# Two-layer modulated block: gated FFNs around a mixer, split-precision matmuls

A Trainium2 kernel in Tile, and a series of changes to it. Each change is traced through the code, then its result is given.

The residual stream `x` lies in SBUF as eight feature blocks of 512 tokens (the mixer copies it to `xd` in DRAM), and each layer runs a gated FFN, a mixer and, by the weight plan, a second gated FFN. `Weights` streams chunks of eight 128x128 blocks from HBM in the order of `weight_plan`, and the scalar engine and the vector or Pool engine split each chunk into `hi` and `lo`, in `split` with two slots per tag. `mm3` multiplies weight and activation halves in three products that accumulate in one PSUM bank. The first FFN starts under `manual_schedule` in pool `p0`, where `first_norm` yields one normalised block at a time to `group`; later work also uses pools opened after `p0` has closed. The framework derives waits from reads and writes of tiles and hands a slot on once its earlier tile is released.

## The inputs

The reference program's inputs, by name, type and shape:

~~~text
x: float32 [1, 256, 1024]
c: float32 [1, 1024]
ctx: float32 [1, 256, 1024]
c_ctx: float32 [1024]
w_mod: float32 [2, 1024, 9216]
b_mod: float32 [2, 9216]
norm_ffn1: float32 [2, 1024]
ffn1_w13: float32 [2, 1024, 5632]
ffn1_w2: float32 [2, 2816, 1024]
norm_mix: float32 [2, 1024]
w_in: float32 [2, 1024, 3600]
hg_lower_bounds: float32 [2, 2, 256]
hg_norm: float32 [2, 256]
na_rpb: float32 [2, 4, 15, 31]
na_norm: float32 [2, 256]
ssm_conv_w: float32 [2, 5, 1024]
ssm_conv_b: float32 [2, 1024]
ssm_a_log: float32 [2, 2, 8]
ssm_dt_bias: float32 [2, 2, 8]
ssm_d: float32 [2, 8]
ssm_norm: float32 [2, 512]
w_out: float32 [2, 1024, 1024]
norm_ffn2: float32 [2, 1024]
ffn2_w13: float32 [2, 1024, 5632]
ffn2_w2: float32 [2, 2816, 1024]
final_norm: float32 [1024]
~~~

## The kernel

This version passes the check below. Parts that the changes do not touch are left out, as marked.

~~~python
import contextlib
import numpy as np
import concourse.bass as bass
import concourse.tile as tile
from concourse import mybir
F32 = mybir.dt.float32
F32R = mybir.dt.float32r
I32 = mybir.dt.int32
BF16 = mybir.dt.bfloat16
AF = mybir.ActivationFunctionType
ALU = mybir.AluOpType
AX = mybir.AxisListType
D = 1024
P = 128
KT = D // P
CTX = 256
T = 512
DFF = 2816
NF = DFF // P
DEPTH = 2
EPS = 1e-6
TINY = 1e-20
NEG = -1e30
CB = 8
NMOD = 2
HOLD = 10
HOLD0 = 5
WARM = (8, 4, 6, 6)
NW0 = 8
NORM_PRIO = 200
NGW = 10
TAGS = {"V": 1, "V2": 1, "ga": 1, "T": 1, "kS": 1, "gs": 2, "h2": 6, "mx": 4, "qk": 4, "n2": 4, "cv": 1, "bc": 4, "xf": 2,
        "bt": 1, "gm": 4, "ew": 2, "cb": 1, "s2": 3}
FPARTS = [range(0, NF // 2), range(NF // 2, NF)]
C_Q, C_FF, C_FB, C_I, C_G = 0, 256, 512, 768, 1024
C_QA, C_KA, C_VA = 1280, 1536, 1792
C_Z, C_XBC, C_DT = 2048, 2560, 3584
C_XS, C_B, C_C = C_XBC, C_XBC + 512, C_XBC + 768
_PAR = [("n1", 8), ("nm", 8), ("n2", 8), ("bmod", 72), ("cw", 40), ("cb", 8), ("hgn", 2),
        ("nan", 2), ("ssn", 4), ("alog", 16), ("dtb", 16), ("dsk", 8), ("lbr", 8), ("wdt", 128),
        ("fin", 8)]
PAR = {}
# ... lines 43 to 46 left out
NPAR = _o
MASKED = [1, 2, 4, 8, 16, 32]
CON = {"id": (0, 128), "U": (128, 256), "L": (256, 384), "SL": (384, 512), "SU": (512, 640)}
# ... lines 50 to 54 left out
NCON = _o + 2
def constants():
    c = np.zeros((P, NCON), np.float32)
    i = np.arange(P)
    a, b = i[:, None], i[None, :]
    c[:, 0:128] = a == b
    c[:, 128:256] = b >= a
    c[:, 256:384] = b <= a
    c[:, 384:512] = a > b
    c[:, 512:640] = a < b
    s, t = (i % 64)[:, None], np.arange(64)[None, :]
    for h in MASKED:
        lo, hi = CON["m%d" % h]
        c[:, lo:hi] = (s // (2 * h) == t // (2 * h)) & (s // h != t // h)
    lo, hi = CON["ind"]
    c[:, lo] = i < 64
    c[:, lo + 1] = i >= 64
    return c
def weight_plan(layer):
    plan, twice = [], []
    def align():
        plan.extend([None] * (-len(plan) % CB))
    def use_twice(blocks):
        align()
        n = len(plan) // CB
        plan.extend(blocks)
        align()
        twice.extend(range(n, len(plan) // CB))
    def ffn(w13, w2, passes, lat_only):
        for fs in FPARTS:
            rest = list(fs)
            if fs is FPARTS[0]:
                group, rest = rest[:2], rest[2:]
                blocks = [(w13, k, c, P) for k in range(KT) for f in group for c in (f * P, DFF + f * P)]
                plan.extend(blocks * passes)
            for f in rest:
                for c in (f * P, DFF + f * P):
                    plan.extend((w13, k, c, P) for k in range(KT))
            tail = [] if lat_only or fs is not FPARTS[-1] else TAIL_F
            for d in range(KT):
                if d not in tail:
                    plan.extend((w2, f, d * P, P) for f in fs)
            if tail:
                use_twice([(w2, f, d * P, P) for d in tail for f in fs])
        align()
    def feat(c):
        plan.extend(("w_in", k, c, P) for k in range(KT))
    def tok(c):
        for k in range(KT):
            plan.extend(("w_in", k, c + j, P) for j in (0, P))
    last = layer == DEPTH - 1
    ffn("ffn1_w13", "ffn1_w2", 1 if layer == 0 else 2, False)
    for step in MIX_ORDER[layer]:
        if step[0] in ("feats", "feats1"):
# ... lines 109 to 117 left out
    for d in range(4, KT):
        if last or d not in TAIL_D:
            plan.extend(("w_out", k, d * P, P) for k in range(KT))
    if not last:
        use_twice([("w_out", k, d * P, P) for d in TAIL_D for k in range(KT)])
    ffn("ffn2_w13", "ffn2_w2", 1 if last else 2, last)
    return plan, twice
WOUT_K = [(0, 2, 3, 1), (4, 5, 6, 7)]
WOUT_B = "dmne"
TAIL_D = [6, 7]
TAIL_F = [5, 6, 7]
MIX_ORDER = [
# ... lines 130 to 136 left out
MIX_ORDER = [MIX_ORDER, MIX_ORDER]
def host_layout(inp):
    g = {k: np.asarray(v) for k, v in inp.items()}
    out = {}
    out["xt"] = np.ascontiguousarray(
        np.concatenate([g["ctx"][0], g["x"][0]], 0).T.reshape(KT, P, T).transpose(1, 0, 2))
    cs = np.stack([g["c"][0], g["c_ctx"]], 0)
    out["ct"] = np.ascontiguousarray(cs.T.reshape(KT, P, 2).transpose(1, 0, 2))
    w0 = g["w_mod"][0][:, :D].reshape(KT, P, KT, P)
    out["wm0"] = np.ascontiguousarray(w0.transpose(2, 1, 0, 3))
    out["cs"] = np.ascontiguousarray(np.broadcast_to(cs.reshape(1, 2 * D), (P, 2 * D)))
    out["con"] = constants()
    par = np.zeros((DEPTH, P, NPAR), np.float32)
    def put(l, name, a):
        lo, hi = PAR[name]
        par[l, :, lo:hi] = a
    def cols(v):
        return v.reshape(-1, P).T
    for l in range(DEPTH):
        put(l, "n1", cols(g["norm_ffn1"][l]))
        put(l, "nm", cols(g["norm_mix"][l]))
        put(l, "n2", cols(g["norm_ffn2"][l]))
        put(l, "bmod", cols(g["b_mod"][l]))
        put(l, "cw", g["ssm_conv_w"][l].reshape(5, 8, P).transpose(2, 1, 0).reshape(P, 40))
        put(l, "cb", cols(g["ssm_conv_b"][l]))
        put(l, "hgn", cols(g["hg_norm"][l]))
        put(l, "nan", cols(g["na_norm"][l]))
        put(l, "ssn", cols(g["ssm_norm"][l]))
        put(l, "alog", g["ssm_a_log"][l].reshape(1, 16))
        put(l, "dtb", g["ssm_dt_bias"][l].reshape(1, 16))
        put(l, "dsk", g["ssm_d"][l].reshape(1, 8))
        put(l, "lbr", g["hg_lower_bounds"].reshape(4, 2, P).transpose(2, 0, 1).reshape(P, 8))
        put(l, "wdt", g["w_in"][l][:, C_DT:C_DT + 16].reshape(KT, P, 16).transpose(1, 0, 2).reshape(P, 128))
        put(l, "fin", cols(g["final_norm"]))
    out["par"] = par
    out["wmod"] = np.ascontiguousarray(g["w_mod"].transpose(0, 2, 1).reshape(DEPTH, 72, P, D))
    blocks = []
    for l in range(DEPTH):
        for b in weight_plan(l)[0]:
            if b is None:
                blocks.append(np.zeros((P, P), np.float32))
            else:
                name, k, c, n = b
                blocks.append(g[name][l][k * P:(k + 1) * P, c:c + n])
    w = np.stack(blocks, 0)
    out["wst"] = np.ascontiguousarray(
        w.reshape(-1, CB, P, P).transpose(0, 2, 1, 3).reshape(-1, P, CB * P))
    col = np.arange(64)
    c0 = np.clip(col - 8, 0, 48)
    inside = (col[None, :] >= c0[:, None]) & (col[None, :] < c0[:, None] + 16)
    dc = np.clip(col[None, :] - col[:, None], -15, 15) + 15
    r = np.arange(4)
    dr = r[None, :] - r[:, None] + 7
    b = g["na_rpb"][:, :, dr[:, None, :, None], dc[None, :, None, :]]
    b = np.where(inside[None, None, None, :, None, :], b, np.float32(NEG)).astype(np.float32)
    b = b.reshape(DEPTH, 4, 2, P, 256).transpose(0, 3, 2, 1, 4)
    out["bias"] = np.ascontiguousarray(b.reshape(DEPTH, P, 2 * 4 * 256))
    return out
class Weights:
    def __init__(self, b):
        self.b = b
        self.n = 0
        self.loads, self.raws = 0, []
        self.splits, self.parts = 0, []
        self.hold = 0
        self.at = 0
# ... lines 203 to 209 left out
    def load(self):
        b = self.b
        r = b.pw.tile([P, CB * P], F32, tag="raw", name="raw%d" % self.loads, bufs=3)
        b.nc.sync.dma_start(out=r, in_=b.io["wst"][self.loads])
        self.loads += 1
        self.raws.append(r)
    def split(self):
        b, nc = self.b, self.b.nc
        if not self.raws:
            self.load()
        r = self.raws.pop(0)
        hi = b.pw.tile([P, CB * P], F32R, tag="hi", name=b.nm("hi"), bufs=2)
        lo = b.pw.tile([P, CB * P], F32R, tag="lo", name=b.nm("lo"), bufs=2)
        nc.scalar.copy(hi, r)
        e = nc.gpsimd if self.splits < 4 else nc.vector
        ins = e.tensor_tensor(out=lo, in0=r, in1=hi.bitcast(F32), op=ALU.subtract)
        self.splits += 1
        self.parts.append((hi, lo))
        if self.hold:
            self.hold -= 1
        else:
            b.do_mod(NMOD, ins)
    def align(self):
        self.n += -self.n % CB
    def take(self, tiles):
        b, nc = self.b, self.b.nc
        out = []
        self.align()
        assert not self.parts
        for pairs in tiles:
            if not self.raws:
                self.load()
            r = self.raws.pop(0)
            self.n += CB
            for j, (hi, lo) in enumerate(pairs):
                s = slice(j * 512, j * 512 + 512)
                nc.scalar.copy(hi, r[:, s])
                nc.vector.tensor_tensor(out=lo, in0=r[:, s], in1=hi.bitcast(F32), op=ALU.subtract)
                out += [(hi[:, q * P:q * P + P], lo[:, q * P:q * P + P]) for q in range(4)]
        return out
    def next(self, n=1):
        b, nc = self.b, self.b.nc
        i = self.n
        hb = CB
        j = i % hb
        if j == 0:
            if not self.parts:
                self.split()
            self.hi, self.lo = self.parts.pop(0)
        if j == self.at:
            c = i // hb + 1
            if not self.parts and c < self.chunks and c not in self.twice:
                self.split()
        assert j + n <= hb, (i, n)
        self.n += n
        s = slice(j * P, (j + n) * P)
        return self.hi[:, s], self.lo[:, s]
class Build:
    def __init__(self, tc, io, out, stop=None, dbg=None):
        self.tc, self.nc, self.io, self.out = tc, tc.nc, io, out
        self.stop, self.dbg = stop, dbg
        self.uid = 0
    def nm(self, s):
        self.uid += 1
        import sys as _s
        f = _s._getframe(1)
        if f.f_code.co_name in ("t2","t4","t8","small","psm","psd","<lambda>"): f = f.f_back
        return "%s_%s%d_%d" % (s, f.f_code.co_name, f.f_lineno, self.uid)
    def psd(self, tag="d"):
        return self.ps.tile([P, 512], F32, tag=tag, name=self.nm("psd"), bufs=2)
    def psm(self, tag="m"):
        return self.ps.tile([P, 512], F32, tag=tag, name=self.nm("psm"), bufs=2)
    def run(self):
        tc, nc = self.tc, self.nc
        with tc.tile_pool(name="keep", bufs=1) as keep, \
                tc.tile_pool(name="pw", bufs=1) as pw, \
                tc.tile_pool(name="ph", bufs=1) as ph, \
                tc.tile_pool(name="ps", bufs=1, space=bass.MemoryType.PSUM) as ps, \
                tc.tile_pool(name="dram", bufs=1, space=bass.MemoryType.DRAM) as dram:
            self.xd = dram.tile([P, KT, T], F32, name="xd")
# ... lines 290 to 296 left out
    def setup(self):
        nc, keep = self.nc, self.keep
        self.x = keep.tile([P, KT, T], F32, name="x")
        self.con = keep.tile([P, NCON], F32, name="con")
        self.par = [keep.tile([P, NPAR], F32, name="par%d" % l) for l in range(DEPTH)]
        self.ct = keep.tile([P, KT, 2], F32, name="ct")
        nc.scalar.dma_start(out=self.ct, in_=self.io["ct"])
        nc.scalar.activation(self.ct, self.ct, AF.Silu)
        self.ones = keep.tile([P, P], F32, name="ones")
        nc.gpsimd.memset(self.ones, 1.0)
        self.slr = keep.tile([P, P], F32R, name="slr")
        self.sur = keep.tile([P, P], F32R, name="sur")
        self.mod = [keep.tile([P, 72, 2], F32, name="mod%d" % l) for l in range(DEPTH)]
        self.modq = []
    def c(self, name):
        lo, hi = CON[name]
        return self.con[:, lo:hi]
    def p(self, l, name, j=None):
        lo, hi = PAR[name]
        if j is None:
            return self.par[l][:, lo:hi]
        return self.par[l][:, lo + j:lo + j + 1]
    def first_loads(self):
        nc = self.nc
        self.wm0 = {}
        nc.sync.dma_start(out=self.con[:, :P], in_=self.io["con"][:, :P])
        for k in range(0, KT, 2):
            nc.sync.dma_start(out=self.x[:, k:k + 2], in_=self.io["xt"][:, k:k + 2])
        nc.sync.dma_start(out=self.par[0], in_=self.io["par"][0])
        for d in range(KT):
            self.load_mod(d)
            if d % 2 == 0:
                self.w.load()
        self.z = self.pm.tile([P, 512], BF16, name="z", tag="z")
        nc.vector.memset(self.z, 0.0)
        self.warm(WARM[0])
        self.csb = self.pm.tile([P, 2, D], F32, name=self.nm("csb"), tag="csb")
        csb = []
        for i, tag in enumerate("ddee"):
            v, h = i // 2, i % 2
            ps = self.psm(tag)
            for k in range(4):
                nc.tensor.matmul(ps[:, k * P:k * P + P], self.ct[:, h * 4 + k, v:v + 1].to_broadcast([P, P]),
                                 self.c("id"), start=True, stop=True)
            csb.append((self.csb[:, v, h * 512:h * 512 + 512], ps))
        self.start_ssq()
        for d in range(KT):
            o = self.ssq if d == 0 else self.ph.tile([P, T], F32, name=self.nm("sq"), tag="h", bufs=16)
            nc.scalar.activation(o, self.x[:, d], AF.Square)
            if d:
                nc.vector.tensor_tensor(out=self.ssq, in0=self.ssq, in1=o, op=ALU.add)
            if d % 2:
                nc.scalar.copy(*csb[d // 2])
        self.warm(WARM[1])
    def warm(self, n):
        for _ in range(n):
            self.nc.tensor.matmul(self.psm("e"), self.z[:, :P], self.z, start=True, stop=True)
    def load_c(self):
        nc = self.nc
        self.csb = self.pm.tile([P, 2, D], F32, name=self.nm("csb"), tag="csb")
        nc.scalar.dma_start(out=self.csb.rearrange("p a b -> p (a b)"), in_=self.io["cs"])
        nc.scalar.activation(self.csb, self.csb, AF.Silu)
    def queue_mod(self, l, ms, hold=None):
        self.w.hold = HOLD if hold is None else hold
        for m in ms:
            for j in range(m * 8, m * 8 + 8):
                self.modq.extend((l, j, v) for v in range(2))
    def do_mod(self, n, ins=None):
        nc = self.nc
        for _ in range(min(n, len(self.modq))):
            l, j, v = self.modq.pop(0)
            if v == 0:
                self.wm = self.pm.tile([P, D], F32, name=self.nm("wm"), tag="wm", bufs=3)
                nc.sync.dma_start(out=self.wm, in_=self.io["wmod"][l, j])
            with contextlib.nullcontext() if ins is None else self.tc.issue_after(getattr(ins, "ins", ins)):
                self.mod_row(l, j, v, self.wm)
    def flush_mod(self):
        self.do_mod(len(self.modq))
    def first_done(self):
        nc = self.nc
        nc.sync.dma_start(out=self.con[:, P:], in_=self.io["con"][:, P:])
        nc.sync.dma_start(out=self.par[1], in_=self.io["par"][1])
        self.lower_bounds()
        self.load_c()
        self.queue_mod(0, [2, 3, 4, 5, 6, 7, 8], HOLD0)
    def load_mod(self, d):
        nc = self.nc
        ws = self.pm.tile([P, KT, P], F32, name=self.nm("ws"), tag="ws", bufs=NW0)
        wc = self.pm.tile([P, D], F32, name=self.nm("wc"), tag="wc", bufs=NW0)
        nc.sync.dma_start(out=ws, in_=self.io["wm0"][d])
        nc.sync.dma_start(out=wc, in_=self.io["wmod"][0, KT + d])
        self.wm0[d] = ws, wc
    def first_shift(self, d):
        nc = self.nc
        ps = self.psm("n")
        for k in range(KT):
            nc.tensor.matmul(ps[:, :2], self.wm0[d][0][:, k], self.ct[:, k], start=k == 0, stop=k == KT - 1)
        nc.scalar.activation(self.mod[0][:, d], ps[:, :2], AF.Identity, bias=self.p(0, "bmod", d))
    def mod_row(self, l, j, v, w):
        junk = self.pm.tile([P, D], BF16, name=self.nm("junk"), tag="junk", bufs=1)
        self.nc.vector.tensor_tensor_reduce(
            junk, w, self.csb[:, v], 1.0, self.p(l, "bmod", j),
            ALU.mult, ALU.add, accum_out=self.mod[l][:, j, v:v + 1])
    def start_ssq(self):
        self.ssq = self.keep.tile([P, T], F32, name=self.nm("ssq"), tag="ssq")
    def add_square(self, d, lo, hi):
        nc = self.nc
        for a in range(lo, hi, CTX):
            x, o = self.x[:, d, a:a + CTX], self.ssq[:, a:a + CTX]
            if d == 0:
                nc.scalar.activation(o, x, AF.Square)
                continue
            s = self.keep.tile([P, CTX], F32, name=self.nm("sq"), tag="sq", bufs=1)
            nc.scalar.activation(s, x, AF.Square)
            nc.vector.tensor_tensor(out=o, in0=o, in1=s, op=ALU.add)
    def residual(self, d, lo, hi, ps, gate, square):
        nc, ins = self.nc, None
        for a, b, v in ((0, CTX, 1), (CTX, T, 0)):
            a, b = max(a, lo), min(b, hi)
            if a >= b:
                continue
            ins = nc.vector.scalar_tensor_tensor(
                out=self.x[:, d, a:b], in0=ps[:, a:b], scalar=gate[:, d, v:v + 1],
                in1=self.x[:, d, a:b], op0=ALU.mult, op1=ALU.add)
        if square and lo < hi:
            self.add_square(d, lo, hi)
        return ins
    def rsqrt(self, src, n, scale):
        nc = self.nc
        big = self.keep.tile([P, 4, 16], F32, name=self.nm("nw"), tag="nw", bufs=2)
# ... lines 427 to 436 left out
        return y
    def bcast_rstd(self, lo, hi, ahead=None):
        nc = self.nc
        nt = (hi - lo) // P
        pa = self.psm()
        for j in range(nt):
            nc.tensor.matmul(pa[:, j:j + 1], self.ssq[:, lo + j * P:lo + (j + 1) * P], self.ones[:, 0:1],
                             start=True, stop=True)
        if ahead:
            ahead()
        y = self.rsqrt(pa[:, :nt], nt, 1.0 / D)
        pb = self.psm()
        for j in range(nt):
            nc.tensor.matmul(pb[:, j * P:(j + 1) * P], y[:, j:j + 1].to_broadcast([P, P]), self.c("id"),
                             start=True, stop=True)
        return pb
    def first_norm(self, l, a, sh, gains):
        nc = self.nc
        def half(d, v):
            self.mod_row(0, KT + d, v, self.wm0[d][1])
        def ahead():
            self.first_shift(0)
            self.warm(WARM[2])
        r = self.bcast_rstd(0, T, ahead)
        self.warm(WARM[3])
        self.w.at = 4
        self.w.split()
        half(0, 0)
        half(0, 1)
        for d in range(KT):
            h, xr = self.hh[d], self.pm.tile([P, T], F32, name=self.nm("xr"), tag="xr", bufs=2)
            nc.vector.tensor_tensor(out=xr, in0=self.x[:, d], in1=r, op=ALU.mult)
            gains(d, 1)
            for lo, v in ((0, 1), (CTX, 0)):
                s = slice(lo, lo + CTX)
                nc.scalar.activation(xr[:, s], xr[:, s], AF.Identity, bias=sh[:, d, v:v + 1],
                                     scale=a[:, d, v:v + 1])
            nc.scalar.copy(h, xr)
            if d + 1 < KT:
                self.first_shift(d + 1)
                half(d + 1, 0)
            nc.vector.tensor_tensor(out=self.hl[d], in0=xr, in1=h.bitcast(F32), op=ALU.subtract)
            if d + 1 < KT:
                half(d + 1, 1)
            yield
        self.w.at = 0
    def norm(self, l, gain, m, halves):
        nc = self.nc
        a = self.keep.tile([P, KT, 2], F32, name=self.nm("na"), tag="nrm_a", bufs=2)
        sh = self.mod[l][:, m * 8:m * 8 + 8, :]
        sc = self.mod[l][:, m * 8 + 8:m * 8 + 16, :]
        start = l == 0 and m == 0
        def gains(d, n):
            nc.vector.scalar_tensor_tensor(
                out=a[:, d:d + n], in0=sc[:, d:d + n], scalar=1.0,
                in1=self.p(l, gain)[:, d:d + n].unsqueeze(2).to_broadcast([P, n, 2]),
                op0=ALU.add, op1=ALU.mult)
        def part(d, lo, hi, r):
            v = 1 if lo < CTX else 0
            t = self.keep.tile([P, 256], F32, name=self.nm("nt"), tag="nt", bufs=2)
            nc.vector.scalar_tensor_tensor(
                out=t, in0=self.x[:, d, lo:hi], scalar=a[:, d, v:v + 1], in1=r[:, :hi - lo],
                op0=ALU.mult, op1=ALU.mult)
            nc.scalar.activation(self.hh[d][:, lo:hi], t, AF.Identity, bias=sh[:, d, v:v + 1])
            nc.vector.scalar_tensor_tensor(
                out=self.hl[d][:, lo:hi], in0=t, scalar=sh[:, d, v:v + 1],
                in1=self.hh[d][:, lo:hi].bitcast(F32), op0=ALU.add, op1=ALU.subtract)
        h = [self.ph.tile([P, T], F32R, name=self.nm("h"), tag="h", bufs=16) for _ in range(2 * KT)]
        self.hh, self.hl = h[::2], h[1::2]
        if start:
            return self.first_norm(l, a, sh, gains)
        gains(0, KT)
        for lo, hi in halves:
            with self.tc.high_priority(offset=NORM_PRIO) if lo == 0 else contextlib.nullcontext():
                r = self.bcast_rstd(lo, hi)
                for d in range(KT):
                    part(d, lo, hi, r)
    def mm3(self, ps, wh, wl, xh, xl, start, stop):
        mm = self.nc.tensor.matmul
        mm(ps, wh, xh, start=start, stop=False)
        mm(ps, wh, xl, start=False, stop=False)
        mm(ps, wl, xh, start=False, stop=stop)
    def dense(self, ps, ws, xh, xl, parts):
        n = len(xh)
        for k in range(n):
            wh, wl = ws() if callable(ws) else ws[k]
            for lo, hi in parts:
                self.mm3(ps[:, lo:hi], wh, wl, xh[k][:, lo:hi], xl[k][:, lo:hi], k == 0, k == n - 1)
    def feat(self, parts=((0, T),), tag="d"):
        ps = self.psd(tag)
        self.dense(ps, self.w.next, self.hh, self.hl, parts)
        return ps
    def group(self, passes, banks="ddee", los=(0, 0, 0, 0), ahead=None):
        ps = [self.psd(t) for t in banks]
        for lo, hi in passes:
            for k in range(KT):
                if ahead:
                    next(ahead)
                for q, o in zip(ps, los):
                    wh, wl = self.w.next()
                    s = slice(max(lo, o), hi)
                    if s.start < hi:
                        self.mm3(q[:, s], wh, wl, self.hh[k][:, s], self.hl[k][:, s], k == 0, k == KT - 1)
        return ps
    def held(self, n):
        out = []
        for _ in range(n):
            w = [self.pm.tile([P, 2, 512], F32R, name=self.nm("gw"), tag="gw", bufs=NGW) for _ in range(2)]
            out.append([(w[0][:, j], w[1][:, j]) for j in range(2)])
        return out
    def tokens(self, tts):
        banks = [self.psd() for _ in range(len(tts) // 2)]
        ps = {t: banks[i // 2][:, i % 2 * 256:i % 2 * 256 + 256] for i, t in enumerate(tts)}
        for k in range(KT):
            wh, wl = self.w.next(2)
            for i, t in enumerate(tts):
                s = slice(t * P, (t + 1) * P)
                self.mm3(ps[t], self.hh[k][:, s], self.hl[k][:, s], wh, wl, k == 0 and i % 2 == 0,
                         k == KT - 1 and i % 2 == 1)
        return ps
    def ffn(self, l, m, lat_only, first):
        nc, tc = self.nc, self.tc
        gate = self.keep.tile([P, KT, 2], F32, name=self.nm("gate"), tag="gate", bufs=2)
        head = None
        if l == 0 and m == 0:
            with tc.tile_pool(name="p0", bufs=1) as self.pm, tc.manual_schedule():
                ahead = first()
                head = self.group([(0, T)], ahead=ahead)
        with tc.tile_pool(name=self.nm("pg"), bufs=1) as pg, \
                tc.tile_pool(name=self.nm("pm"), bufs=1) as self.pm:
            if head:
                self.first_done()
            else:
                first()
                head = self.group([(CTX, T)] if lat_only else [(0, CTX), (CTX, T)])
            for i, fs in enumerate(FPARTS):
                self.ffn_part(l, m, lat_only, pg, fs, gate, i == 0, i == len(FPARTS) - 1, head)
            self.flush_mod()
    def ffn_part(self, l, m, lat_only, pg, fs, gate, first, last, head):
        nc = self.nc
        lo, hi = (CTX, T) if lat_only else (0, T)
        both = [(0, CTX), (CTX, T)]
        n = len(fs)
        gh, gl = [], []
        for f in range(n):
            if head:
                pu, pgt = head.pop(0), head.pop(0)
            else:
                pu = self.feat([(lo, hi)])
                pgt = self.feat([(lo, hi)], "e")
            s = pg.tile([P, T], F32, name=self.nm("silu"), tag="silu", bufs=2)
            nc.scalar.activation(s[:, lo:hi], pgt[:, lo:hi], AF.Silu)
            nc.vector.tensor_tensor(out=s[:, lo:hi], in0=s[:, lo:hi], in1=pu[:, lo:hi], op=ALU.mult)
            a = pg.tile([P, T], F32R, name=self.nm("gh"), tag="g", bufs=2 * n)
            b = pg.tile([P, T], F32R, name=self.nm("gl"), tag="g", bufs=2 * n)
            nc.scalar.copy(a[:, lo:hi], s[:, lo:hi])
            ins = nc.vector.tensor_tensor(out=b[:, lo:hi], in0=s[:, lo:hi], in1=a[:, lo:hi].bitcast(F32),
                                          op=ALU.subtract)
            gh.append(a)
            gl.append(b)
        if first:
            gm = m + 2
            nc.vector.tensor_scalar(out=gate, in0=self.mod[l][:, gm * 8:gm * 8 + 8, :], scalar1=0.5,
                                    scalar2=None, op0=ALU.mult)
        if last:
            self.start_ssq()
        def acc(d, parts, tag, ws=self.w.next):
            ps = self.psd(tag)
            self.dense(ps, ws, gh, gl, parts)
            for a, b in parts:
                self.residual(d, a, b, ps, gate, last)
        for d in range(KT):
            if last and not lat_only and d in TAIL_F:
                continue
            acc(d, [(lo, hi)], "de"[d % 2])
        if last:
            if not lat_only:
                ws = self.w.take(self.held(-(-len(TAIL_F) * n // CB)))
                for part, tag in zip(both, "de"):
                    for i, d in enumerate(TAIL_F):
                        acc(d, [part], tag, ws[i * n:])
            self.w.align()
    def tt(self, tag, shape, dt=F32):
        return self.px.tile(shape, dt, tag=tag, name=self.nm(tag), bufs=TAGS[tag])
    def small(self, shape, tag, bufs=2, dt=F32):
        return self.px.tile(shape, dt, tag=tag, name=self.nm(tag), bufs=bufs)
    def split(self, mk, lo, hi, src, scale=None):
        nc = self.nc
        a, b = mk(), mk()
        if scale is None:
            nc.scalar.copy(a[:, lo:hi], src)
            nc.vector.tensor_tensor(out=b[:, lo:hi], in0=src, in1=a[:, lo:hi].bitcast(F32), op=ALU.subtract)
        else:
            nc.scalar.activation(a[:, lo:hi], src, AF.Copy, scale=scale)
            nc.vector.scalar_tensor_tensor(out=b[:, lo:hi], in0=src, scalar=scale,
                                           in1=a[:, lo:hi].bitcast(F32), op0=ALU.mult, op1=ALU.subtract)
        return a, b
    def lower_bounds(self):
        nc = self.nc
        nc.vector.tensor_copy(self.slr, self.c("SL"))
        nc.vector.tensor_copy(self.sur, self.c("SU"))
        u = self.p(0, "lbr").rearrange("p (d l f) -> p d l f", d=2, l=2)
        k = self.keep.tile([P, 6, 4], F32, name="lbk")
        mx, e, sm = k[:, 0], k[:, 1:3], k[:, 3]
        v = lambda a: a.rearrange("p (d f) -> p d f", d=2)
        nc.vector.tensor_tensor(out=v(mx), in0=u[:, :, 0], in1=u[:, :, 1], op=ALU.max)
        for l in range(2):
            nc.vector.tensor_tensor(out=v(e[:, l]), in0=u[:, :, l], in1=v(mx), op=ALU.subtract)
        nc.scalar.activation(e, e, AF.Exp)
        nc.vector.tensor_tensor(out=sm, in0=e[:, 0], in1=e[:, 1], op=ALU.add)
        nc.vector.reciprocal(sm, sm)
        for l in range(2):
            nc.vector.tensor_tensor(out=e[:, l], in0=e[:, l], in1=sm, op=ALU.mult)
        self.lb = self.keep.tile([P, 2, 4], F32, name="lb")
        self.oml = self.keep.tile([P, 2, 4], F32, name="oml")
        nc.vector.tensor_tensor(out=self.lb[:, 0], in0=e[:, 0], in1=e[:, 0], op=ALU.subtract)
        nc.vector.tensor_tensor(out=mx, in0=e[:, 0], in1=e[:, 1], op=ALU.add)
        nc.vector.tensor_tensor(out=self.lb[:, 1], in0=mx, in1=e[:, 0], op=ALU.subtract)
        nc.vector.tensor_scalar(out=self.oml, in0=self.lb, scalar1=-1.0, scalar2=1.0, op0=ALU.mult, op1=ALU.add)
    def pump(self, n=None):
        while self.active and (n is None or n > 0):
            ran = False
            for g in list(self.active):
                if n is not None and n <= 0:
                    return
                cond = self.active[g]
                if cond is not None and not cond():
                    continue
                try:
                    self.active[g] = next(g)
                except StopIteration:
                    del self.active[g]
                ran = True
                if n is not None:
                    n -= 1
            if not ran:
                return
    def mixer(self, l, last):
# ... lines 675 to 677 left out
        self.tts = [2, 3] if last else [0, 1, 2, 3]
        self.mx = {}
        self.have = set()
        self.gs, self.qk, self.xf, self.bc = {}, {}, {}, {}
        self.active = {}
        with tc.tile_pool(name=self.nm("px"), bufs=1) as self.px:
            self.nc.sync.dma_start(out=self.xd, in_=self.x)
            self.xt4, self.ys4 = self.x[:, 0:4], self.x[:, 4:8]
            lat_only = (C_Q, C_G, C_QA, C_C)
            for step in MIX_ORDER[l]:
                if step[0] in ("feat", "feats", "feats1"):
                    cs = step[1:]
                    lo = [self.lo if any(b <= c < b + 256 for b in lat_only) else 0 for c in cs]
                    if len(cs) == 1:
                        pss = [self.feat([(lo[0], T)])]
                    elif step[0] == "feats1":
                        pss = self.group([(0, T)], "ddmm", lo)
                    else:
                        pss = self.group([(0, CTX), (CTX, T)], los=lo)
                    for c, lo, ps in zip(cs, lo, pss):
                        self.feature(c, lo, ps)
                elif step[0] == "tok":
# ... lines 700 to 720 left out
    def held_last(self):
        g = [[self.tt(t, [P, 512], F32R) for t in ("n2", "bc")] for _ in range(4)]
        return [g[:2], g[2:]]
    def feature(self, c, lo, ps):
        if C_XBC <= c < C_DT:
            self.conv((c - C_XBC) // P, ps, lo)
        elif C_QA <= c < C_VA:
            self.na_in((c - C_QA) // P, ps, lo)
        else:
            self.hg_in(c, ps, lo)
    def rows(self, t, off, dims, r=None):
        a = t if r is None else t[r]
        a = a[(slice(None),) + (0,) * (len(a.shape) - 2)]
        return bass.AP(tensor=a.tensor, offset=a.offset + off, ap=[list(a.ap[0])] + [list(d) for d in dims])
    def v_in(self, j, ps):
        nc = self.nc
        if j == 0:
            self.V = self.tt("V", [P, 4, 512])
        for t in range(0, 4, 2):
            nc.scalar.copy(self.V[:, t:t + 2, j * 256:j * 256 + 256], self.pair(ps[t]))
        if j == 0:
            self.V2 = self.tt("V2", [P, 4, 256])
            nc.scalar.dma_start(out=self.V2[64:128], in_=self.V[0:64, :, 0:256])
            nc.scalar.dma_start(out=self.V2[0:64], in_=self.V[64:128, :, 0:256])
    def pair(self, a):
        return bass.AP(tensor=a.tensor, offset=a.offset, ap=[list(a.ap[0]), [256, 2], [1, 256]])
# ... lines 747 to 773 left out
    def hg(self, p):
# ... lines 775 to 830 left out
        U = [self.psm(), self.psm()]
# ... lines 832 to 839 left out
        S = self.tt("kS", [P, 2, 8, 64])
# ... lines 841 to 884 left out
    def na_in(self, j, ps, lo):
        nc = self.nc
        t = self.qk[j] = self.tt("qk", [P, T])
        if j < 2:
            nc.scalar.activation(t[:, lo:], ps[:, lo:], AF.Copy, scale=0.125)
        else:
            nc.scalar.copy(t, ps)
# ... lines 892 to 968 left out
    def dt(self):
# ... lines 970 to 1002 left out
        A = self.small([P, 16], "A", 1)
# ... lines 1004 to 1024 left out
    def ssm(self):
# ... lines 1026 to 1116 left out
        for f in range(4):
# ... lines 1118 to 1120 left out
            mk = lambda: self.ph.tile([P, T], F32R, name=self.nm("mx"), tag="h", bufs=16)
            self.mx[4 + f] = self.split(mk, lo, T, pf[:, lo:], self.p(l, "ssn", f))
            yield
    def z_in(self, j, ps):
        if j == 0:
            self.zs = {t: self.tt("gm", [P, 512]) for t in self.tts}
        for t in self.tts:
            self.nc.scalar.activation(self.zs[t][:, j * 256:j * 256 + 256], ps[t], AF.Silu)
    def w_out(self, l, last):
# ... lines 1130 to 1149 left out
        if not last:
            ws = self.w.take(self.held_last())
            for part, tag in zip(halves, "de"):
                for i, d in enumerate(TAIL_D):
                    self.w_out_block(gate, xh, xl, d, part, tag, ws[i * KT:])
    def w_out_block(self, gate, xh, xl, d, part, tag, ws):
        q = self.psd(tag)
        self.dense(q, ws, xh, xl, [part])
        self.residual(d, *part, q, gate, True)
    def dump_mix(self):
        nc = self.nc
        for k in range(8):
            t = self.tt("h2", [P, T])
            nc.gpsimd.memset(t, 0.0)
            nc.vector.tensor_tensor(out=t[:, self.lo:], in0=self.mx[k][0][:, self.lo:].bitcast(F32),
                                    in1=self.mx[k][1][:, self.lo:].bitcast(F32), op=ALU.add)
            nc.sync.dma_start(out=self.dbgout[:, k], in_=t)
    def layer(self, l):
# ... lines 1168 to 1170 left out
        halves = [(CTX, T)] if last else both
        def first():
            if l == 0:
                self.first_loads()
                return self.norm(l, "n1", 0, both)
            self.norm(l, "n1", 0, both)
            self.load_c()
            self.queue_mod(l, [4, 5, 6, 7, 8])
        def second():
            self.norm(l, "n2", 6, halves)
            self.load_c()
            if not last:
                self.queue_mod(l + 1, [0, 1, 2, 3])
        def dump(name):
            if self.stop == "%s_%d" % (name, l):
                nc.sync.dma_start(out=self.dbgout, in_=self.x)
                return True
            return False
# ... lines 1189 to 1197 left out
    def final(self):
        nc, l = self.nc, 0
        r = self.bcast_rstd(CTX, T)
        for d in range(KT):
            t = self.keep.tile([P, 256], F32, name=self.nm("fin"), tag="nt", bufs=2)
            nc.vector.scalar_tensor_tensor(out=t, in0=self.x[:, d, CTX:], scalar=self.p(0, "fin", d),
                                           in1=r[:, :256], op0=ALU.mult, op1=ALU.mult)
            nc.sync.dma_start(out=self.out[:, d], in_=t)
_INS = ["xt", "cs", "con", "par", "ct", "wm0", "wmod", "wst", "bias"]
def kernel(**inputs):
    import concourse.bacc as bacc
    from concourse.bass_utils import run_bass_kernel_spmd
    arrays = host_layout(inputs)
    nc = bacc.Bacc("TRN2", target_bir_lowering=False, num_devices=1)
    io = {n: nc.dram_tensor("in_" + n, arrays[n].shape, F32, kind="ExternalInput").ap() for n in _INS}
    out = nc.dram_tensor("out_x", (P, KT, 256), F32, kind="ExternalOutput").ap()
    with tile.TileContext(nc) as tc:
        Build(tc, io, out).run()
    r = run_bass_kernel_spmd(nc, [{"in_" + n: arrays[n] for n in _INS}], core_ids=[0])
    y = r.results[0]["out_x"]
    return np.ascontiguousarray(y.transpose(2, 1, 0).reshape(1, 256, D))
~~~

## The check

Each version is built for the chip and then run in the instruction-level simulator with its race detector on. The run must end, and the outputs must be finite and agree with the reference within bounds. A version can fail by a data race (a PSUM bank conflict among them), a semaphore race, a deadlock, NaN or inf, wrong values, a read of memory that it has not written, or a refusal by the build. The simulator fills memory that was never written with NaN and refuses most reads of bytes that still belong to an earlier tile. Tile gives a tile its slot at its first write; tiles of one tag take their slots in the order in which the code first writes them, while other ready work may be reordered; a deadlock over slots is found when the kernel is built.

## Change 1, to the kernel above

~~~diff
--- before.py
+++ after.py
@@ -475,9 +475,8 @@
             if d + 1 < KT:
                 self.first_shift(d + 1)
                 half(d + 1, 0)
+                half(d + 1, 1)
             nc.vector.tensor_tensor(out=self.hl[d], in0=xr, in1=h.bitcast(F32), op=ALU.subtract)
-            if d + 1 < KT:
-                half(d + 1, 1)
             yield
         self.w.at = 0
     def norm(self, l, gain, m, halves):
@@ -532,12 +531,22 @@
             for k in range(KT):
                 if ahead:
                     next(ahead)
+                    self.side_by_side(ps, k)
+                    continue
                 for q, o in zip(ps, los):
                     wh, wl = self.w.next()
                     s = slice(max(lo, o), hi)
                     if s.start < hi:
                         self.mm3(q[:, s], wh, wl, self.hh[k][:, s], self.hl[k][:, s], k == 0, k == KT - 1)
         return ps
+    def side_by_side(self, ps, k):
+        mm = self.nc.tensor.matmul
+        ws = [self.w.next() for _ in ps]
+        for q, (wh, wl) in zip(ps, ws):
+            mm(q, wh, self.hh[k], start=k == 0, stop=False)
+            mm(q, wl, self.hh[k], start=False, stop=False)
+        for q, (wh, wl) in zip(ps, ws):
+            mm(q, wh, self.hl[k], start=False, stop=k == KT - 1)
     def held(self, n):
         out = []
         for _ in range(n):
~~~

The change makes `group` call a new `side_by_side` when `ahead` is given, which takes four weight pairs at once and issues all `hh` products before the `hl` products, and moves `half(d + 1, 1)` before the write of `hl[d]`. Two things are to be checked: whether the `hi` and `lo` slots stay unreused until the held pairs are read, and whether each bank's `start` and `stop` bracket all its products.

The only call with `ahead` passes `[(0, T)]` and four banks, so each of the eight `k` takes four blocks. `CB` is 8, so the four calls of `next` see `j` 0 to 3 at an even `k` and 4 to 7 at an odd one. All four pairs in `ws` are slices of one `hi` and one `lo`. With `self.w.at = 4`, chunk n + 2 is split at k = 2n + 3 into the slot of chunk n, whose last products were issued at k = 2n + 1. For these slots the split waits only for reads that stand earlier in the code.

Each `q` is `[P, 512]` F32, one whole 2 KiB bank, and "PSUM — Partial Sum Buffer" in the Trainium skill limits an opening matmul's clearing to its own bank. Per bank 24 products run: `wh` with `hh[0]` alone has `start=True`, and `wh` with `hl[7]`, issued last, alone has the stop.

`half(d + 1, 1)` reads only `wm0`, `csb` and `bmod`, and `hl[d]` is still written before the `yield`.

Verdict: it passes the check.

Result: the version passed the check.

## Change 2, on top of change 1

~~~diff
--- before.py
+++ after.py
@@ -25,7 +25,8 @@
 NMOD = 2
 HOLD = 10
 HOLD0 = 5
-WARM = (8, 4, 6, 6)
+WARM = (8, 8, 2, 6)
+SHIFT_DVE = (5, 7)
 NW0 = 8
 NORM_PRIO = 200
 NGW = 10
@@ -345,8 +346,8 @@
             nc.scalar.activation(o, self.x[:, d], AF.Square)
             if d:
                 nc.vector.tensor_tensor(out=self.ssq, in0=self.ssq, in1=o, op=ALU.add)
-            if d % 2:
-                nc.scalar.copy(*csb[d // 2])
+        for o, ps in csb:
+            nc.scalar.copy(o, ps)
         self.warm(WARM[1])
     def warm(self, n):
         for _ in range(n):
@@ -376,18 +377,23 @@
         nc = self.nc
         nc.sync.dma_start(out=self.con[:, P:], in_=self.io["con"][:, P:])
         nc.sync.dma_start(out=self.par[1], in_=self.io["par"][1])
-        self.lower_bounds()
-        self.load_c()
+        old, self.csb = self.csb, self.pm.tile([P, 2, D], F32, name=self.nm("csb"), tag="csb")
+        nc.sync.dma_start(out=self.csb, in_=old)
         self.queue_mod(0, [2, 3, 4, 5, 6, 7, 8], HOLD0)
     def load_mod(self, d):
         nc = self.nc
-        ws = self.pm.tile([P, KT, P], F32, name=self.nm("ws"), tag="ws", bufs=NW0)
+        on_dve = d in SHIFT_DVE
+        ws = self.pm.tile([P, D] if on_dve else [P, KT, P], F32, name=self.nm("ws"), tag="ws", bufs=NW0)
         wc = self.pm.tile([P, D], F32, name=self.nm("wc"), tag="wc", bufs=NW0)
-        nc.sync.dma_start(out=ws, in_=self.io["wm0"][d])
+        nc.sync.dma_start(out=ws, in_=self.io["wmod"][0, d] if on_dve else self.io["wm0"][d])
         nc.sync.dma_start(out=wc, in_=self.io["wmod"][0, KT + d])
         self.wm0[d] = ws, wc
     def first_shift(self, d):
         nc = self.nc
+        if d in SHIFT_DVE:
+            for v in range(2):
+                self.mod_row(0, d, v, self.wm0[d][0])
+            return
         ps = self.psm("n")
         for k in range(KT):
             nc.tensor.matmul(ps[:, :2], self.wm0[d][0][:, k], self.ct[:, k], start=k == 0, stop=k == KT - 1)
@@ -462,10 +468,11 @@
         self.w.at = 4
         self.w.split()
         half(0, 0)
-        half(0, 1)
         for d in range(KT):
             h, xr = self.hh[d], self.pm.tile([P, T], F32, name=self.nm("xr"), tag="xr", bufs=2)
             nc.vector.tensor_tensor(out=xr, in0=self.x[:, d], in1=r, op=ALU.mult)
+            if d == 0:
+                half(0, 1)
             gains(d, 1)
             for lo, v in ((0, 1), (CTX, 0)):
                 s = slice(lo, lo + CTX)
@@ -580,6 +587,8 @@
                 head = self.group([(CTX, T)] if lat_only else [(0, CTX), (CTX, T)])
             for i, fs in enumerate(FPARTS):
                 self.ffn_part(l, m, lat_only, pg, fs, gate, i == 0, i == len(FPARTS) - 1, head)
+                if l == 0 and m == 0 and i == 0:
+                    self.lower_bounds()
             self.flush_mod()
     def ffn_part(self, l, m, lat_only, pg, fs, gate, first, last, head):
         nc = self.nc
@@ -642,16 +651,17 @@
         return a, b
     def lower_bounds(self):
         nc = self.nc
-        nc.vector.tensor_copy(self.slr, self.c("SL"))
+        self.tc.keep_in_program_order(nc.vector.tensor_copy(self.slr, self.c("SL")))
         nc.vector.tensor_copy(self.sur, self.c("SU"))
         u = self.p(0, "lbr").rearrange("p (d l f) -> p d l f", d=2, l=2)
         k = self.keep.tile([P, 6, 4], F32, name="lbk")
         mx, e, sm = k[:, 0], k[:, 1:3], k[:, 3]
         v = lambda a: a.rearrange("p (d f) -> p d f", d=2)
-        nc.vector.tensor_tensor(out=v(mx), in0=u[:, :, 0], in1=u[:, :, 1], op=ALU.max)
+        self.tc.keep_in_program_order(
+            nc.vector.tensor_tensor(out=v(mx), in0=u[:, :, 0], in1=u[:, :, 1], op=ALU.max))
         for l in range(2):
             nc.vector.tensor_tensor(out=v(e[:, l]), in0=u[:, :, l], in1=v(mx), op=ALU.subtract)
-        nc.scalar.activation(e, e, AF.Exp)
+        self.tc.keep_in_program_order(nc.scalar.activation(e, e, AF.Exp))
         nc.vector.tensor_tensor(out=sm, in0=e[:, 0], in1=e[:, 1], op=ALU.add)
         nc.vector.reciprocal(sm, sm)
         for l in range(2):
~~~

The change replaces `load_c` in `first_done` by a DMA from the first `csb`, computes shifts 5 and 7 with `mod_row`, runs `lower_bounds` after the first `ffn_part`, and reorders the start. Two things are to be checked: whether `old` still owns its bytes when the DMA into the new `csb` reads it, and whether `mod_row` gives `first_shift` the right columns of `mod[0]` from `wmod`.

`first_done` runs after `p0` has closed, and `old` is a tile of `p0` whose last reader is `nc.sync.dma_start(out=self.csb, in_=old)`. Per partition `p0` holds at least 76 KiB (`ws` 32, `wc` 32, `csb` 8, `xr` 4), `pg` 48, the new `pm` 62 (`gw` 40, `wm` 12, `csb` 8, `junk` 2), `ph` 32, `pw` 28 and `x` 16. That is 262 KiB against about 208 usable in "SBUF — State Buffer" of the Trainium skill. So `pg` and `pm` take over the space of `p0` once its tiles are released. `old` is released by the DMA, the DMA needs the new `csb`, and the new `csb` needs `p0` released: a circle.

Behind it, `s` in `ffn_part` is a `pg` tile, so no Silu reads the head. The group keeps both "d" and both "e" banks, and the next `feat` pair gets none. Its two chunks keep both `hi` slots, the following split waits, and three loads fill `raw`.

`mod_row` itself is right: row p of `wmod[0, d]` holds column d·128 + p. The build deadlocks.

Verdict: it deadlocks.

Result: the version deadlocked.

~~~text
DeadlockException: Deadlock detected!
Tile psd_feat532_132_577 (needed by I-578, InstMatmult from kernel.py::522) is waiting for a slot of tag 'd' of pool 'ps' (bufs=2); all of that tag's slots are held by psd_group536_64_234, psd_group536_65_235.
Tile hi_split222_136_623 (needed by I-625, InstTensorCopy from kernel.py::224) is waiting for a slot of tag 'hi' of pool 'pw' (bufs=2); all of that tag's slots are held by hi_split222_121_535, hi_split222_133_592.
Tile psd_feat532_135_608 (needed by I-609, InstMatmult from kernel.py::522) is waiting for a slot of tag 'e' of pool 'ps' (bufs=2); all of that tag's slots are held by psd_group536_66_236, psd_group536_67_237.
[cut]
~~~

## Change 3, on top of change 1

~~~diff
--- before.py
+++ after.py
@@ -25,7 +25,8 @@
 NMOD = 2
 HOLD = 10
 HOLD0 = 5
-WARM = (8, 4, 6, 6)
+WARM = (8, 8, 2, 6)
+SHIFT_DVE = (5, 7)
 NW0 = 8
 NORM_PRIO = 200
 NGW = 10
@@ -330,7 +331,7 @@
         self.z = self.pm.tile([P, 512], BF16, name="z", tag="z")
         nc.vector.memset(self.z, 0.0)
         self.warm(WARM[0])
-        self.csb = self.pm.tile([P, 2, D], F32, name=self.nm("csb"), tag="csb")
+        self.csb = self.pc.tile([P, 2, D], F32, name=self.nm("csb"), tag="csb")
         csb = []
         for i, tag in enumerate("ddee"):
             v, h = i // 2, i % 2
@@ -345,8 +346,8 @@
             nc.scalar.activation(o, self.x[:, d], AF.Square)
             if d:
                 nc.vector.tensor_tensor(out=self.ssq, in0=self.ssq, in1=o, op=ALU.add)
-            if d % 2:
-                nc.scalar.copy(*csb[d // 2])
+        for o, ps in csb:
+            nc.scalar.copy(o, ps)
         self.warm(WARM[1])
     def warm(self, n):
         for _ in range(n):
@@ -376,18 +377,21 @@
         nc = self.nc
         nc.sync.dma_start(out=self.con[:, P:], in_=self.io["con"][:, P:])
         nc.sync.dma_start(out=self.par[1], in_=self.io["par"][1])
-        self.lower_bounds()
-        self.load_c()
         self.queue_mod(0, [2, 3, 4, 5, 6, 7, 8], HOLD0)
     def load_mod(self, d):
         nc = self.nc
-        ws = self.pm.tile([P, KT, P], F32, name=self.nm("ws"), tag="ws", bufs=NW0)
+        on_dve = d in SHIFT_DVE
+        ws = self.pm.tile([P, D] if on_dve else [P, KT, P], F32, name=self.nm("ws"), tag="ws", bufs=NW0)
         wc = self.pm.tile([P, D], F32, name=self.nm("wc"), tag="wc", bufs=NW0)
-        nc.sync.dma_start(out=ws, in_=self.io["wm0"][d])
+        nc.sync.dma_start(out=ws, in_=self.io["wmod"][0, d] if on_dve else self.io["wm0"][d])
         nc.sync.dma_start(out=wc, in_=self.io["wmod"][0, KT + d])
         self.wm0[d] = ws, wc
     def first_shift(self, d):
         nc = self.nc
+        if d in SHIFT_DVE:
+            for v in range(2):
+                self.mod_row(0, d, v, self.wm0[d][0])
+            return
         ps = self.psm("n")
         for k in range(KT):
             nc.tensor.matmul(ps[:, :2], self.wm0[d][0][:, k], self.ct[:, k], start=k == 0, stop=k == KT - 1)
@@ -462,10 +466,11 @@
         self.w.at = 4
         self.w.split()
         half(0, 0)
-        half(0, 1)
         for d in range(KT):
             h, xr = self.hh[d], self.pm.tile([P, T], F32, name=self.nm("xr"), tag="xr", bufs=2)
             nc.vector.tensor_tensor(out=xr, in0=self.x[:, d], in1=r, op=ALU.mult)
+            if d == 0:
+                half(0, 1)
             gains(d, 1)
             for lo, v in ((0, 1), (CTX, 0)):
                 s = slice(lo, lo + CTX)
@@ -566,20 +571,24 @@
     def ffn(self, l, m, lat_only, first):
         nc, tc = self.nc, self.tc
         gate = self.keep.tile([P, KT, 2], F32, name=self.nm("gate"), tag="gate", bufs=2)
-        head = None
         if l == 0 and m == 0:
-            with tc.tile_pool(name="p0", bufs=1) as self.pm, tc.manual_schedule():
-                ahead = first()
-                head = self.group([(0, T)], ahead=ahead)
+            with tc.tile_pool(name="pc", bufs=1) as self.pc:
+                with tc.tile_pool(name="p0", bufs=1) as self.pm, tc.manual_schedule():
+                    head = self.group([(0, T)], ahead=first())
+                self.ffn_parts(l, m, lat_only, gate, self.first_done, head)
+            return
+        self.ffn_parts(l, m, lat_only, gate, first)
+    def ffn_parts(self, l, m, lat_only, gate, first, head=None):
+        tc = self.tc
         with tc.tile_pool(name=self.nm("pg"), bufs=1) as pg, \
                 tc.tile_pool(name=self.nm("pm"), bufs=1) as self.pm:
-            if head:
-                self.first_done()
-            else:
-                first()
+            first()
+            if not head:
                 head = self.group([(CTX, T)] if lat_only else [(0, CTX), (CTX, T)])
             for i, fs in enumerate(FPARTS):
                 self.ffn_part(l, m, lat_only, pg, fs, gate, i == 0, i == len(FPARTS) - 1, head)
+                if l == 0 and m == 0 and i == 0:
+                    self.lower_bounds()
             self.flush_mod()
     def ffn_part(self, l, m, lat_only, pg, fs, gate, first, last, head):
         nc = self.nc
@@ -642,16 +651,17 @@
         return a, b
     def lower_bounds(self):
         nc = self.nc
-        nc.vector.tensor_copy(self.slr, self.c("SL"))
+        self.tc.keep_in_program_order(nc.vector.tensor_copy(self.slr, self.c("SL")))
         nc.vector.tensor_copy(self.sur, self.c("SU"))
         u = self.p(0, "lbr").rearrange("p (d l f) -> p d l f", d=2, l=2)
         k = self.keep.tile([P, 6, 4], F32, name="lbk")
         mx, e, sm = k[:, 0], k[:, 1:3], k[:, 3]
         v = lambda a: a.rearrange("p (d f) -> p d f", d=2)
-        nc.vector.tensor_tensor(out=v(mx), in0=u[:, :, 0], in1=u[:, :, 1], op=ALU.max)
+        self.tc.keep_in_program_order(
+            nc.vector.tensor_tensor(out=v(mx), in0=u[:, :, 0], in1=u[:, :, 1], op=ALU.max))
         for l in range(2):
             nc.vector.tensor_tensor(out=v(e[:, l]), in0=u[:, :, l], in1=v(mx), op=ALU.subtract)
-        nc.scalar.activation(e, e, AF.Exp)
+        self.tc.keep_in_program_order(nc.scalar.activation(e, e, AF.Exp))
         nc.vector.tensor_tensor(out=sm, in0=e[:, 0], in1=e[:, 1], op=ALU.add)
         nc.vector.reciprocal(sm, sm)
         for l in range(2):
~~~

The change keeps the first `csb` in a new pool `pc` around `p0` and `ffn_parts`, drops `load_c` from `first_done`, computes shifts 5 and 7 with `mod_row`, and runs `lower_bounds` later. Two things are to be checked: whether `csb` stays allocated until the last `mod_row` that `flush_mod` issues, and whether `slr`, `sur`, `lb` and `oml` are written before their first readers.

`ffn` opens `pc` first; inside it `p0` opens and closes, then `ffn_parts` runs, and only then does `pc` close. `first_done` queues 7 x 8 x 2 = 112 rows, and `self.flush_mod()` at the end of `ffn_parts` issues those still queued. Each queued `mod_row` takes `junk` and `wm` from the later `pm` and reads `csb` from `pc`, so the release of `p0` depends on none of them. The content also serves: the matmuls with `self.c("id")` spread the silu of `ct` over all partitions, the vector that `load_c` would form from `cs`.

`lower_bounds` is called after the first `ffn_part`. Its inputs, `con[:, P:]` and `par[0]`, come by DMAs earlier in the code. `ffn_part` names none of `slr`, `sur`, `lb` and `oml`, and `weight_plan` places the mixer's blocks behind all of ffn1, so a mixer reader comes later and waits on the writes.

For shifts 5 and 7, row p of `wmod[0, d]` is column d·128 + p, and `mod_row` fills `mod[0][:, d]` one turn before it serves as bias.

Verdict: it passes the check.

Result: the version passed the check.

## Change 4, on top of change 3

~~~diff
--- before.py
+++ after.py
@@ -24,9 +24,11 @@
 CB = 8
 NMOD = 2
 HOLD = 10
-HOLD0 = 5
-WARM = (8, 8, 2, 6)
-SHIFT_DVE = (5, 7)
+HOLD0 = 2
+WARM = (8, 12, 2, 4)
+LATE_SCALE = 0
+NPOOL = 4
+SHIFT_DVE = ()
 NW0 = 8
 NORM_PRIO = 200
 NGW = 10
@@ -144,7 +146,8 @@
     cs = np.stack([g["c"][0], g["c_ctx"]], 0)
     out["ct"] = np.ascontiguousarray(cs.T.reshape(KT, P, 2).transpose(1, 0, 2))
     w0 = g["w_mod"][0][:, :D].reshape(KT, P, KT, P)
-    out["wm0"] = np.ascontiguousarray(w0.transpose(2, 1, 0, 3))
+    w1 = g["w_mod"][0][:, D:D + P].reshape(KT, P, 1, P)
+    out["wm0"] = np.ascontiguousarray(np.concatenate([w0, w1], 2).transpose(2, 1, 0, 3))
     out["cs"] = np.ascontiguousarray(np.broadcast_to(cs.reshape(1, 2 * D), (P, 2 * D)))
     out["con"] = constants()
     par = np.zeros((DEPTH, P, NPAR), np.float32)
@@ -222,7 +225,7 @@
         hi = b.pw.tile([P, CB * P], F32R, tag="hi", name=b.nm("hi"), bufs=2)
         lo = b.pw.tile([P, CB * P], F32R, tag="lo", name=b.nm("lo"), bufs=2)
         nc.scalar.copy(hi, r)
-        e = nc.gpsimd if self.splits < 4 else nc.vector
+        e = nc.gpsimd if self.splits < NPOOL else nc.vector
         ins = e.tensor_tensor(out=lo, in0=r, in1=hi.bitcast(F32), op=ALU.subtract)
         self.splits += 1
         self.parts.append((hi, lo))
@@ -331,7 +334,7 @@
         self.z = self.pm.tile([P, 512], BF16, name="z", tag="z")
         nc.vector.memset(self.z, 0.0)
         self.warm(WARM[0])
-        self.csb = self.pc.tile([P, 2, D], F32, name=self.nm("csb"), tag="csb")
+        self.csb = self.pm.tile([P, 2, D], F32, name=self.nm("csb"), tag="csb")
         csb = []
         for i, tag in enumerate("ddee"):
             v, h = i // 2, i % 2
@@ -346,12 +349,12 @@
             nc.scalar.activation(o, self.x[:, d], AF.Square)
             if d:
                 nc.vector.tensor_tensor(out=self.ssq, in0=self.ssq, in1=o, op=ALU.add)
-        for o, ps in csb:
-            nc.scalar.copy(o, ps)
+            if d % 2:
+                nc.scalar.copy(*csb[d // 2])
         self.warm(WARM[1])
     def warm(self, n):
         for _ in range(n):
-            self.nc.tensor.matmul(self.psm("e"), self.z[:, :P], self.z, start=True, stop=True)
+            self.nc.tensor.matmul(self.psm("n"), self.z[:, :P], self.z, start=True, stop=True)
     def load_c(self):
         nc = self.nc
         self.csb = self.pm.tile([P, 2, D], F32, name=self.nm("csb"), tag="csb")
@@ -382,20 +385,20 @@
         nc = self.nc
         on_dve = d in SHIFT_DVE
         ws = self.pm.tile([P, D] if on_dve else [P, KT, P], F32, name=self.nm("ws"), tag="ws", bufs=NW0)
-        wc = self.pm.tile([P, D], F32, name=self.nm("wc"), tag="wc", bufs=NW0)
+        wc = self.pm.tile([P, D] if d else [P, KT, P], F32, name=self.nm("wc"), tag="wc", bufs=NW0)
         nc.sync.dma_start(out=ws, in_=self.io["wmod"][0, d] if on_dve else self.io["wm0"][d])
-        nc.sync.dma_start(out=wc, in_=self.io["wmod"][0, KT + d])
+        nc.sync.dma_start(out=wc, in_=self.io["wmod"][0, KT + d] if d else self.io["wm0"][KT])
         self.wm0[d] = ws, wc
-    def first_shift(self, d):
-        nc = self.nc
-        if d in SHIFT_DVE:
+    def first_shift(self, d, j=0):
+        nc = self.nc
+        if j == 0 and d in SHIFT_DVE:
             for v in range(2):
                 self.mod_row(0, d, v, self.wm0[d][0])
             return
         ps = self.psm("n")
         for k in range(KT):
-            nc.tensor.matmul(ps[:, :2], self.wm0[d][0][:, k], self.ct[:, k], start=k == 0, stop=k == KT - 1)
-        nc.scalar.activation(self.mod[0][:, d], ps[:, :2], AF.Identity, bias=self.p(0, "bmod", d))
+            nc.tensor.matmul(ps[:, :2], self.wm0[d][j][:, k], self.ct[:, k], start=k == 0, stop=k == KT - 1)
+        nc.scalar.activation(self.mod[0][:, j * KT + d], ps[:, :2], AF.Identity, bias=self.p(0, "bmod", j * KT + d))
     def mod_row(self, l, j, v, w):
         junk = self.pm.tile([P, D], BF16, name=self.nm("junk"), tag="junk", bufs=1)
         self.nc.vector.tensor_tensor_reduce(
@@ -460,17 +463,18 @@
             self.mod_row(0, KT + d, v, self.wm0[d][1])
         def ahead():
             self.first_shift(0)
+            if not LATE_SCALE:
+                self.first_shift(0, 1)
             self.warm(WARM[2])
         r = self.bcast_rstd(0, T, ahead)
+        if LATE_SCALE:
+            self.first_shift(0, 1)
         self.warm(WARM[3])
         self.w.at = 4
         self.w.split()
-        half(0, 0)
         for d in range(KT):
             h, xr = self.hh[d], self.pm.tile([P, T], F32, name=self.nm("xr"), tag="xr", bufs=2)
             nc.vector.tensor_tensor(out=xr, in0=self.x[:, d], in1=r, op=ALU.mult)
-            if d == 0:
-                half(0, 1)
             gains(d, 1)
             for lo, v in ((0, 1), (CTX, 0)):
                 s = slice(lo, lo + CTX)
~~~

The change allocates the first `csb` from `self.pm`, computes the first scale block with matmuls through `first_shift(0, 1)` in place of `half(0, v)`, empties `SHIFT_DVE`, and moves `warm` to tag "n". Two things are to be checked: whether `mod[0][:, KT]` is complete before `gains(0, 1)` reads it, and whether `csb` still owns its bytes when the `mod_row` calls queued by `first_done` read it.

`load_mod(0)` fills `wc` from `wm0[KT]` as `[P, KT, P]`, and `first_shift(0, 1)` sums its eight blocks in one bank. The activation writes both columns of `mod[0][:, KT]` from inside `bcast_rstd`, ahead of `gains(0, 1)`. This place holds.

`csb` is now a tile of `p0`, and `first_done` makes no other. The 112 queued `mod_row` calls therefore read a `p0` tile after `p0` has closed, while their `wm` and `junk` come from the next `pm`. `p0`, `pg`, `pm`, `ph`, `pw` and `x` need at least 254 KiB per partition (76, 48, 54, 32, 28 and 16), and "SBUF — State Buffer" in the Trainium skill gives about 208, so `pg` and `pm` take over the space of `p0`. That space is free only when `csb` is released, after the last `mod_row`; but a `mod_row` needs `junk` in that space. The circle is closed.

`s` in `pg` waits too, so the group's tiles keep "d" 2 of 2 and "e" 2 of 2. The next `feat` pair gets no bank, its chunks keep both `hi` slots, and three further loads fill `raw`. The build deadlocks.

Verdict: it deadlocks.

Result: the version deadlocked.

~~~text
DeadlockException: Deadlock detected!
Tile psd_feat534_130_600 (needed by I-601, InstMatmult from kernel.py::524) is waiting for a slot of tag 'd' of pool 'ps' (bufs=2); all of that tag's slots are held by psd_group538_68_245, psd_group538_69_246.
Tile hi_split225_134_646 (needed by I-648, InstTensorCopy from kernel.py::227) is waiting for a slot of tag 'hi' of pool 'pw' (bufs=2); all of that tag's slots are held by hi_split225_120_560, hi_split225_131_615.
Tile psd_feat534_133_631 (needed by I-632, InstMatmult from kernel.py::524) is waiting for a slot of tag 'e' of pool 'ps' (bufs=2); all of that tag's slots are held by psd_group538_70_247, psd_group538_71_248.
[cut]
~~~

## Change 5, on top of change 3

~~~diff
--- before.py
+++ after.py
@@ -24,9 +24,11 @@
 CB = 8
 NMOD = 2
 HOLD = 10
-HOLD0 = 5
-WARM = (8, 8, 2, 6)
-SHIFT_DVE = (5, 7)
+HOLD0 = 2
+WARM = (8, 12, 2, 4)
+LATE_SCALE = 0
+NPOOL = 4
+SHIFT_DVE = ()
 NW0 = 8
 NORM_PRIO = 200
 NGW = 10
@@ -144,7 +146,8 @@
     cs = np.stack([g["c"][0], g["c_ctx"]], 0)
     out["ct"] = np.ascontiguousarray(cs.T.reshape(KT, P, 2).transpose(1, 0, 2))
     w0 = g["w_mod"][0][:, :D].reshape(KT, P, KT, P)
-    out["wm0"] = np.ascontiguousarray(w0.transpose(2, 1, 0, 3))
+    w1 = g["w_mod"][0][:, D:D + P].reshape(KT, P, 1, P)
+    out["wm0"] = np.ascontiguousarray(np.concatenate([w0, w1], 2).transpose(2, 1, 0, 3))
     out["cs"] = np.ascontiguousarray(np.broadcast_to(cs.reshape(1, 2 * D), (P, 2 * D)))
     out["con"] = constants()
     par = np.zeros((DEPTH, P, NPAR), np.float32)
@@ -222,7 +225,7 @@
         hi = b.pw.tile([P, CB * P], F32R, tag="hi", name=b.nm("hi"), bufs=2)
         lo = b.pw.tile([P, CB * P], F32R, tag="lo", name=b.nm("lo"), bufs=2)
         nc.scalar.copy(hi, r)
-        e = nc.gpsimd if self.splits < 4 else nc.vector
+        e = nc.gpsimd if self.splits < NPOOL else nc.vector
         ins = e.tensor_tensor(out=lo, in0=r, in1=hi.bitcast(F32), op=ALU.subtract)
         self.splits += 1
         self.parts.append((hi, lo))
@@ -351,7 +354,7 @@
         self.warm(WARM[1])
     def warm(self, n):
         for _ in range(n):
-            self.nc.tensor.matmul(self.psm("e"), self.z[:, :P], self.z, start=True, stop=True)
+            self.nc.tensor.matmul(self.psm("n"), self.z[:, :P], self.z, start=True, stop=True)
     def load_c(self):
         nc = self.nc
         self.csb = self.pm.tile([P, 2, D], F32, name=self.nm("csb"), tag="csb")
@@ -382,20 +385,20 @@
         nc = self.nc
         on_dve = d in SHIFT_DVE
         ws = self.pm.tile([P, D] if on_dve else [P, KT, P], F32, name=self.nm("ws"), tag="ws", bufs=NW0)
-        wc = self.pm.tile([P, D], F32, name=self.nm("wc"), tag="wc", bufs=NW0)
+        wc = self.pm.tile([P, D] if d else [P, KT, P], F32, name=self.nm("wc"), tag="wc", bufs=NW0)
         nc.sync.dma_start(out=ws, in_=self.io["wmod"][0, d] if on_dve else self.io["wm0"][d])
-        nc.sync.dma_start(out=wc, in_=self.io["wmod"][0, KT + d])
+        nc.sync.dma_start(out=wc, in_=self.io["wmod"][0, KT + d] if d else self.io["wm0"][KT])
         self.wm0[d] = ws, wc
-    def first_shift(self, d):
-        nc = self.nc
-        if d in SHIFT_DVE:
+    def first_shift(self, d, j=0):
+        nc = self.nc
+        if j == 0 and d in SHIFT_DVE:
             for v in range(2):
                 self.mod_row(0, d, v, self.wm0[d][0])
             return
         ps = self.psm("n")
         for k in range(KT):
-            nc.tensor.matmul(ps[:, :2], self.wm0[d][0][:, k], self.ct[:, k], start=k == 0, stop=k == KT - 1)
-        nc.scalar.activation(self.mod[0][:, d], ps[:, :2], AF.Identity, bias=self.p(0, "bmod", d))
+            nc.tensor.matmul(ps[:, :2], self.wm0[d][j][:, k], self.ct[:, k], start=k == 0, stop=k == KT - 1)
+        nc.scalar.activation(self.mod[0][:, j * KT + d], ps[:, :2], AF.Identity, bias=self.p(0, "bmod", j * KT + d))
     def mod_row(self, l, j, v, w):
         junk = self.pm.tile([P, D], BF16, name=self.nm("junk"), tag="junk", bufs=1)
         self.nc.vector.tensor_tensor_reduce(
@@ -460,17 +463,20 @@
             self.mod_row(0, KT + d, v, self.wm0[d][1])
         def ahead():
             self.first_shift(0)
+            if not LATE_SCALE:
+                self.first_shift(0, 1)
             self.warm(WARM[2])
         r = self.bcast_rstd(0, T, ahead)
+        if LATE_SCALE:
+            self.first_shift(0, 1)
         self.warm(WARM[3])
         self.w.at = 4
         self.w.split()
         half(0, 0)
+        half(0, 1)
         for d in range(KT):
             h, xr = self.hh[d], self.pm.tile([P, T], F32, name=self.nm("xr"), tag="xr", bufs=2)
             nc.vector.tensor_tensor(out=xr, in0=self.x[:, d], in1=r, op=ALU.mult)
-            if d == 0:
-                half(0, 1)
             gains(d, 1)
             for lo, v in ((0, 1), (CTX, 0)):
                 s = slice(lo, lo + CTX)
@@ -480,8 +486,9 @@
             if d + 1 < KT:
                 self.first_shift(d + 1)
                 half(d + 1, 0)
+            nc.vector.tensor_tensor(out=self.hl[d], in0=xr, in1=h.bitcast(F32), op=ALU.subtract)
+            if d + 1 < KT:
                 half(d + 1, 1)
-            nc.vector.tensor_tensor(out=self.hl[d], in0=xr, in1=h.bitcast(F32), op=ALU.subtract)
             yield
         self.w.at = 0
     def norm(self, l, gain, m, halves):
~~~

The change loads `wm0[0][1]` as a matmul block and computes the first scale with `first_shift(0, 1)`, puts both `half(0, v)` calls before the loop, empties `SHIFT_DVE`, and moves `warm` to tag "n". Two things are to be checked: whether `wm0[0][1]` has the shape and layout that `mod_row` needs in `half(0, v)`, and whether `psm("n")` slots are reused only after `first_shift`'s results are read.

`load_mod(0)` fills `wc` as `[P, KT, P]` from `self.io["wm0"][KT]`. By the transpose in `host_layout`, partition p holds at [k, n] the weight of row k·128 + p and column D + n. `first_shift(0, 1)` needs just that: its matmuls contract over p, sum over k, and the activation writes correct scales to `mod[0][:, 8]`.

`half(0, 0)` and `half(0, 1)` follow and pass the same tile to `mod_row`, which multiplies a partition's 1024 elements by `csb[:, v]` and sums them. That needs column D + p over all rows, as `wmod` stores it. Here element k·128 + n is row k·128 + p of column D + n, so weights of 128 columns meet entries of the wrong rows. `accum_out` overwrites both columns of `mod[0][:, 8]`, later in the code than `first_shift(0, 1)`, and `gains(0, 1)` reads the result. Feature block 0 is scaled wrongly for all 512 tokens.

Each `psm("n")` is a new tile on two slots, and a slot that `first_shift` filled is handed on after the activation has read it. The output is finite and wrong.

Verdict: it gives wrong values.

Result: the version gave wrong values.

~~~text
output 0 (1, 256, 1024): relative error 2.117e-01 (under 2e-2 is asked for); farthest at (0, 29, 606): 2.05861496925354 for 0.1354794055223465
~~~
